# A change to a kernel

A Trainium2 kernel in raw Bass. Each change is traced through the code before it is run; then its result is given, and at the end why.

## The inputs

From the reference program:

~~~python
D_MODEL = 1024
BATCH = 1
SEQ = 1024
DEPTH = 1
DEC_BATCH = 8
DEC_SEQ = 8
PAST_LEN = 8192
PAGE_SIZE = 128
MIX_WIDTH = D_MODEL
WIDTH_A = MIX_WIDTH // 2
WIDTH_B = MIX_WIDTH - WIDTH_A
CHUNK = 128
HEADS_A = 8
HEAD_DIM_A = WIDTH_A // HEADS_A
POOL_WINDOWS = (2, 4, 8, 16)
POOL_GROUPS = len(POOL_WINDOWS)
POOL_GROUP_DIM = WIDTH_B // POOL_GROUPS
POOL_HIST = max(POOL_WINDOWS) - 1
PROJ_WIDTH = 2 * WIDTH_A + WIDTH_B
N_MEM = 256
X_HEADS = 4
X_HEAD_DIM = D_MODEL // X_HEADS
N_EXPERT_GROUPS = 4
EXPERTS_PER_GROUP = 4
N_EXPERTS = N_EXPERT_GROUPS * EXPERTS_PER_GROUP
TOP_K_INNER = 2
D_EXPERT = D_MODEL // 4
EPS = 1e-6
kernel_name = "hymba_gmlp_pool_hmoe_step"
~~~

The reference program's inputs, by name, type and shape:

~~~text
x_prompt: float32 [1, 1024, 1024]
x_sample: float32 [8, 8, 1024]
cache_mem_k: float32 [1, 8, 256, 4, 256]
cache_mem_v: float32 [1, 8, 256, 4, 256]
state_pool: float32 [1, 8, 15, 512]
mem_prompt: float32 [1, 256, 1024]
g_mix: float32 [1, 1024]
w_in: float32 [1, 1024, 1536]
g_v: float32 [1, 512]
w_s: float32 [1, 8, 128, 128]
b_s: float32 [1, 8, 128]
w_pool: float32 [1, 4, 128, 128]
s_pool: float32 [1, 512]
w_out: float32 [1, 1024, 1024]
g_mem: float32 [1024]
g_xattn: float32 [1, 1024]
w_xq: float32 [1, 1024, 1024]
w_xk: float32 [1, 1024, 1024]
w_xv: float32 [1, 1024, 1024]
w_xo: float32 [1, 1024, 1024]
g_ffn: float32 [1, 1024]
w_group: float32 [1, 1024, 4]
b_group: float32 [1, 4]
w_router: float32 [1, 1024, 16]
b_router: float32 [1, 16]
w_gate: float32 [1, 16, 1024, 256]
w_up: float32 [1, 16, 1024, 256]
w_down: float32 [1, 16, 256, 1024]
g_final: float32 [1024]
~~~

## The kernel

This version passes the check below. Parts that the changes do not touch are left out, as marked.

~~~python
from contextlib import ExitStack
import numpy as np
import concourse.bass as bass
from concourse import mybir
F32 = mybir.dt.float32
I32 = mybir.dt.int32
BF16 = mybir.dt.bfloat16
F32R = mybir.dt.float32r
ALU = mybir.AluOpType
ACT = mybir.ActivationFunctionType
AX_X = mybir.AxisListType.X
ds = bass.ds
P = 128
D = 1024
KC = D // P
SEQ = 1024
NB, NL = 8, 8
ROWS_S = NB * NL
NT = SEQ // P + 1
TS = NT - 1
WA = 512
HA, DHA = 8, 64
# ... lines 23 to 26 left out
MC = NM // P
# ... lines 28 to 39 left out
XG = 3
DONE = 3
XS = 6
NLP = P // 4
EARLY = EG
# ... lines 45 to 91 left out
def front_stage(nc, io, keep, base, x1_dram, kt_dram, vt_dram):
    sem = Sems(nc, keep["all"], "f")
    def at(n, s, kb, d=F32):
        return nc.alloc_sbuf_tensor_at("f_" + n, s, d, offset=base + int(kb * KB))
    ps, ident, nhalf, gcol = keep["ps"], keep["ident"], keep["nhalf"], keep["gcol"]
    SLAB = [P, KC, 512]
    win_raw = [at(f"win_raw{i}", SLAB, 32 * i) for i in range(3)]
    win_l = [at(f"win_l{i}", SLAB, 32 * i, F32R) for i in range(3)]
    win_h = [at(f"win_h{i}", SLAB, 32 * i + 16, F32R) for i in range(3)]
    rg_raw = [at(f"rg_raw{i}", SLAB, 96 + 32 * i) for i in range(2)]
    rg_l = [at(f"rg_l{i}", SLAB, 96 + 32 * i, F32R) for i in range(2)]
# ... lines 103 to 109 stand in the diff
    poolT = at("poolT", [P, WA], W + 36)
    wsT = at("wsT", [P, HA, P], W + 38)
# ... lines 112 to 121 stand in the diff
    kT = [at(f"kT{m}", [P, KC, P], W + 4 + 4 * m) for m in range(MC)]
    gmem, gmix = gcol[:, 0:KC], gcol[:, KC:2 * KC]
    rg_src = [io["w_xk"][0], io["w_xk"][1], io["w_xv"][0], io["w_xv"][1], io["w_out"][0], io["w_out"][1]]
    PLACE = [(rg_raw[0], rg_h[0], rg_l[0]), (rg_raw[1], rg_h[1], rg_l[1]), (win_raw[2], win_h[2], win_l[2]),
             (rg_raw[0], rg_h[0], rg_l[0]), (rg_raw[1], rg_h[1], rg_l[1]), (rg_raw[0], rg_h[0], rg_l[0])]
    c_ld, m_ld, wk0_ld, win_ld = sem("c_ld"), sem("m_ld", MC), sem("wk0_ld", 2), sem("win_ld", 3)
    rg_ld, x_ld, mix_ld, band_ld = sem("rg_ld", 2), sem("x_ld", 3), sem("mix_ld"), sem("band_ld")
    rhi_ok, rlo_ok, whi_ok, wlo_ok = (sem(n) for n in ("rhi_ok", "rlo_ok", "whi_ok", "wlo_ok"))
    const_ok, kv_ps, nat_ok, kT_ps, kT_ok = (sem(n) for n in ("const_ok", "kv_ps", "nat_ok", "kT_ps", "kT_ok"))
    k_st, v_st, kT_st, vT_ps, vT_ok = sem("k_st"), sem("v_st", 2), sem("kT_st"), sem("vT_ps"), sem("vT_ok")
    (sq_ok, r_ok, tr_ps, hTh_ok, hT_ok, v_ps, z_ps, u_ps, vg_ok, vsq_ok, vr_ok, v_ok, z_ok,
     u_ok, pool_ps, mix_ps, mixed_ok, poolT_ok, a_ok, y_ps, aT_ps, yh_ok, ah_ok, y_ok, aT_ok, out_ps, x1_ok) = (
        sem(n) for n in ("sq_ok", "r_ok", "tr_ps", "hTh_ok", "hT_ok", "v_ps", "z_ps",
                         "u_ps", "vg_ok", "vsq_ok", "vr_ok", "v_ok", "z_ok", "u_ok", "pool_ps", "mix_ps", "mixed_ok",
                         "poolT_ok", "a_ok", "y_ps", "aT_ps", "yh_ok", "ah_ok", "y_ok", "aT_ok", "out_ps", "x1_ok"))
    x1_st, cv_st, smp_st = sem("x1_st", 3), sem("cv_st"), sem("smp_st")
    WIN = (1, 2, 0)
    ORD = [TS] + list(range(TS))
# ... lines 140 to 149 stand in the diff
            for m in range(MC):
                sp.wait_ge(nat_ok, MC * h + m + 1)
                sp.dma_start(io["mem_k"][m * P:(m + 1) * P, h * 512:(h + 1) * 512], nat[m][h][:, :]).then_inc(k_st, 16)
        def store_v(h):
# ... lines 154 to 169 stand in the diff
        for dst, src in ((bandp[:, :, :], io["bandp"][:, 1]), (w_pool[:, :, :], io["w_pool"]),
                         (gv[:, :], io["g_v"].to_broadcast([P, WA])), (bias[:, :, :], io["bias"]),
# ... lines 172 to 177 stand in the diff
        for m in range(MC):
            sp.wait_ge(kT_ok, m + 1)
            sp.dma_start(kt_dram[:, :, m * P:(m + 1) * P], kT[m][:, :, :]).then_inc(kT_st, 16)
        sp.wait_ge(kv_ps, 6)
        load_win(2)
        store_v(0)
# ... lines 184 to 203 stand in the diff
                sp.dma_start(band[:, :, :], io["band"][:, 1]).then_inc(band_ld, 16)
            if s >= TS:
                start_attention(sp, s - TS)
            sp.wait_ge(x1_ok, 2 * s)
# ... lines 208 to 213 stand in the diff
            sp.wait_ge(x1_st[b], 16 * len(range(b, NT, 3)))
        sp.wait_ge(k_st, 16 * (2 * MC + 1))
# ... lines 216 to 219 left out
    def pool_program(pool):
        pool.memset(ident[:, :], 0.0).then_inc(const_ok, 1)
        pool.memset(nhalf[:, :], -0.5).then_inc(const_ok, 1)
        pool.wait_ge(const_ok, 2)
        pool.affine_select(out=ident[:, :], in_=ident[:, :], compare_op=ALU.not_equal, fill=1.0, base=0,
                           pattern=[[-1, P]], channel_multiplier=1).then_inc(const_ok, 1)
        def rms(c, n, width, ok):
            pool.tensor_scalar(st[:, c + 1:c + 2], st[:, c:c + 1], 1.0 / width, EPS, ALU.mult, ALU.add).then_inc(ok, 1)
            pool.wait_ge(ok, 2 * n + 1)
            pool.tensor_tensor(st[:, c + 2:c + 3], st[:, c + 1:c + 2], nhalf[:, :], ALU.pow).then_inc(ok, 1)
        for m in range(MC):
            pool.wait_ge(sq_ok, m + 1)
            rms(4 * m, m, D, r_ok)
        def x_rms(s):
            pool.wait_ge(sq_ok, MC + s + 1)
            if s >= 2:
                pool.wait_ge(vg_ok, s - 1)
# ... lines 237 to 241 left out
        pool.affine_select(out=wsTs[:, :, :], in_=wsTs[:, :, :], compare_op=ALU.is_ge, fill=0.0, base=0,
                           pattern=[[0, HA], [1, ROWS_S]], channel_multiplier=-1).then_inc(const_ok, 1)
        pool.tensor_tensor(w_pool[:, :, :].rearrange("p g n -> p (g n)"), w_pool[:, :, :].rearrange("p g n -> p (g n)"),
                           mixed[:, :], ALU.mult).then_inc(const_ok, 1)
        pool.affine_select(out=wsT[:, :, :], in_=wsT[:, :, :], compare_op=ALU.is_ge, fill=0.0, base=0,
                           pattern=[[0, HA], [1, P]], channel_multiplier=-1).then_inc(const_ok, 1)
        for s in range(NT):
            if s + 1 < NT:
                x_rms(s + 1)
            pool.wait_ge(vsq_ok, s + 1)
            if s >= 1:
                pool.wait_ge(v_ok, s)
            rms(16, s, WA, vr_ok)
            if s == TS or s == 0:
# ... lines 256 to 259 left out
                if s:
                    pool.dma_start(io["pool_p"], z[s % 2][P - HIST:P, :]).then_inc(smp_st, 16)
# ... lines 262 to 274 stand in the diff
            act.wait_ge(win_ld[i], 32 if i == 2 else 16)
# ... lines 276 to 287 stand in the diff
            act.wait_ge(r_ok, 2 * m + 2)
            if n >= 4:
                act.wait_ge(kT_ps, m + 1)
                act.wait_ge(k_st, 16 * 2 * MC)
# ... lines 292 to 315 stand in the diff
        hi_slab(2)
        square(0)
        hi_win(0)
        natural(2, KVB[2])
# ... lines 320 to 330 stand in the diff
            if s == NT:
                start_attention(act)
            if s >= 1:
# ... lines 334 to 338 left out
                act.copy(poolT[:, :], ps[:, 6, :]).then_inc(poolT_ok, 1)
            if s < NT:
# ... lines 341 to 349 left out
                act.activation(v[:, :], ps[:, 3, :], ACT.Gelu_apprx_tanh, scale=xr(s)).then_inc(vg_ok, 1)
                act.wait_ge(vg_ok, s + 1)
# ... lines 352 to 358 stand in the diff
                act.wait_ge(y_ps, s)
                if s >= 2:
                    act.wait_ge(out_ps, 2 * (s - 1))
                act.copy(cTh[:, KC // 2:KC, :], turned(6)).then_inc(yh_ok, 1)
                act.wait_ge(aT_ps, s)
                act.copy(cTh[:, 0:KC // 2, :], turned(5)).then_inc(ah_ok, 1)
            if s < NT:
                act.wait_ge(u_ps, s + 1)
                if s == 0:
                    act.wait_ge(v_st[1], 16 * MC)
                act.activation(u[:, :], ps[:, 2, :], ACT.Gelu_apprx_tanh, scale=xr(s)).then_inc(u_ok, 1)
                if s + 1 < NT:
                    hi_hT(s + 1)
# ... lines 372 to 380 stand in the diff
        def lo_win(i):
            for c in range(KC):
                dve.wait_ge(whi_ok, KC * i + c + 1)
# ... lines 384 to 401 stand in the diff
        lo_win(0)
        lo_slab(3)
        for m in range(MC):
            dve.wait_ge(kT_ps, m + 1)
            dve.tensor_copy(kT[m][:, :, :], turned2).then_inc(kT_ok, 1)
# ... lines 407 to 413 left out
        lo_slab(4)
        lo_win(2)
        for s in range(NT + 1):
            if s == NT:
                start_attention(dve)
            if s >= 1:
                if s == 1:
                    dve.wait_ge(const_ok, 3 + 2)
# ... lines 422 to 428 left out
                dve.tensor_tensor(u[:, :], u[:, :], mixed[:, :], ALU.mult).then_inc(a_ok, 1)
# ... lines 430 to 434 left out
            if s >= 1:
                dve.wait_ge(yh_ok, s)
                dve.tensor_tensor(cTl[:, KC // 2:KC, :], turned(6), cTh[:, KC // 2:KC, :].bitcast(F32),
                                  ALU.subtract).then_inc(y_ok, 1)
                dve.wait_ge(ah_ok, s)
                dve.tensor_tensor(cTl[:, 0:KC // 2, :], turned(5), cTh[:, 0:KC // 2, :].bitcast(F32),
                                  ALU.subtract).then_inc(aT_ok, 1)
            if s < NT:
# ... lines 443 to 453 left out
                if s == 0:
                    lo_slab(5)
            if s >= 1:
                for h in range(2):
                    dve.wait_ge(out_ps, 2 * (s - 1) + h + 1)
# ... lines 459 to 478 stand in the diff
                    if n == 0:
                        pe.wait_ge(hT_ok, KC * m + c + 1)
                    pe.matmul(ps[:, bank, :], mTh[m][:, c, :], hi[:, c, :], start=(c == 0), stop=False)
# ... lines 482 to 500 stand in the diff
            if s == 0:
                pe.wait_ge(mix_ld, 16 * 9)
                pe.wait_ge(const_ok, 3 + 1)
            if s == 1:
                pe.wait_ge(band_ld, 32)
                pe.wait_ge(const_ok, 3 + 3)
# ... lines 507 to 520 left out
            rows, wt = (P, wsT) if s else (ROWS_S, wsTs)
# ... lines 522 to 525 left out
        def turn_mixed(s):
            pe.wait_ge(poolT_ok, s + 1)
            if s == 0:
                pe.wait_ge(const_ok, 3 + 2)
# ... lines 530 to 534 left out
            for c in range(WA // P):
                last = pe.transpose(ps[:, 5, c * P:(c + 1) * P], u[:, c * P:(c + 1) * P], ident[:, :])
            last.then_inc(aT_ps, 1)
        def out(s):
            pe.wait_ge(aT_ok, s + 1)
            for h in range(2):
# ... lines 541 to 544 left out
                hi, lo = PLACE[4 + h][1:]
                last = split_product(pe, ps[:, 7 if h == 0 else 5, :],
# ... lines 547 to 566 stand in the diff
                last = pe.transpose(ps[:, 6 - 2 * m + c // 4, c % 4 * P:(c % 4 + 1) * P],
                                    nat[m][c // 4][:, c % 4 * P:(c % 4 + 1) * P], ident[:, :])
            last.then_inc(vT_ps, 1)
        for s in range(NT + 1):
# ... lines 571 to 574 left out
            if s < NT:
                pe.wait_ge(hT_ok, 2 * KC + s + 1)
# ... lines 577 to 583 stand in the diff
            if s == NT:
                start_attention(pe, 1)
            if s < NT:
# ... lines 587 to 589 left out
                    pe.wait_ge(vT_ok, MC)
                project(s, 1, 4, z_ps)
# ... lines 592 to 599 stand in the diff
                         smp_st=smp_st, tr_ps=tr_ps, hTh_ok=hTh_ok, hT_ok=hT_ok, sq_ok=sq_ok, r_ok=r_ok, const_ok=const_ok, u_ok=u_ok, yh_ok=yh_ok, junk=junk)
    return sp_program, pool_program, act_program, dve_program, pe_program
def attention_stage(nc, io, keep, base, x1_dram, kt_dram, vt_dram):
# ... lines 603 to 605 left out
    def at(n, s, kb, d=F32):
        return nc.alloc_sbuf_tensor_at("t_" + n, s, d, offset=base + int(kb * KB))
    X, ps, ident, nhalf = (keep[n] for n in ("x", "ps", "ident", "nhalf"))
    gx = keep["gcol"][:, 2 * KC:3 * KC]
# ... lines 610 to 624 left out
    hTh, hTl = ([at(f"hT{n}{i}", [P, KC, P], (160, 12)[i] + (0 if n == "h" else 4), F32R) for i in range(2)] for n in "hl")
    E = at("E", [P, D], 170)
    pTh, pTl = at("pTh", [P, KC, P], 4, F32R), at("pTl", [P, KC, P], 8, F32R)
    junk = [at(f"junk{i}", [P, D], (170, 178)[i], BF16) for i in range(2)]
    st, sm, gxs = keep["ast"], keep["asm"], keep["gxs"]
    wq_ld, wqT_ld, xS_ld, kt_ld, vt_ld, wo_ld = (sem(n) for n in ("wq_ld", "wqT_ld", "xS_ld", "kt_ld", "vt_ld", "wo_ld"))
# ... lines 631 to 637 stand in the diff
         "hS_ok", "qS_ps", "qS_ok", "qT_ps", "qT_ok", "fold_ps", "fh_ok", "fl_ok", "ks_ps", "max_ok",
# ... lines 639 to 641 left out
    turned = lambda b: ps[:, b:b + 2, :].rearrange("p b (c t) -> p (b c) t", t=P)
# ... lines 643 to 650 left out
    def sp_early(sp, part):
        if part == 0:
# ... lines 653 to 655 left out
            sp.wait_ge(F["u_ps"], NT)
            sp.wait_ge(F["x1_st"][0], 16)
            for g in range(2):
                sp.dma_start(xS[g * ROWS_S:(g + 1) * ROWS_S, :], x1_dram[TS * P:TS * P + ROWS_S, :]).then_inc(xS_ld, 16)
# ... lines 660 to 677 left out
    def sp_program(sp):
        def load_x(t, which):
            sp.dma_start(X[:, t, :], x1_dram[t * P:(t + 1) * P, :]).then_inc(x_ld[which], 16)
# ... lines 681 to 696 left out
    def pool_program(pool):
# ... lines 698 to 701 left out
        for n in range(NT):
# ... lines 703 to 708 left out
            if n == 0:
                pool.wait_ge(r_ok, 2 * TH0 + 2)
                pool.wait_ge(F["out_ps"], 2 * NT)
                for g in range(2):
                    rows = slice(g * ROWS_S, (g + 1) * ROWS_S)
                    pool.wait_ge(zero_ok, 6 + 2 + g)
                    pool.tensor_copy(xS2[rows, :], xS[rows, g * 512:(g + 1) * 512]).then_inc(zero_ok, 1)
                pool.wait_ge(zero_ok, 6 + 4)
    def act_early(act):
        act.wait_ge(xS_ld, 32)
        act.wait_ge(sq_ok, TH0)
        act.activation(F["junk"][:, :], xS[:, :], ACT.Square, accum_out=st[:, 0:1]).then_inc(sq_ok, 1)
    def act_program(act, start_routing):
        def square(t):
            act.wait_ge(x_ld[0 if t < 3 else 1 if t < 7 else 2], (48, 64, 16)[0 if t < 3 else 1 if t < 7 else 2])
            act.wait_ge(sq_ok, TH0 + t + 1)
            act.activation(junk[t >= 2][:, :], X[:, t, :], ACT.Square, accum_out=st[:, 4 * t + 4:4 * t + 5]).then_inc(sq_ok, 1)
        def fold_hi(k):
            act.wait_ge(fold_ps, k + 1)
            if k < KC:
                if k == 0:
                    act.wait_ge(zero_ok, 6 + 1)
                act.activation(WKh[:, k, :], wide(fold_bank(k)), ACT.Identity, scale=gxs[:, k:k + 1]).then_inc(fh_ok, 1)
            else:
                if k == KC + 4:
                    act.wait_ge(zero_ok, 6 + 4)
                act.copy(VWh[k - KC][:, :], wide(fold_bank(k))).then_inc(fh_ok, 1)
        def exps(k, bank, out, scale):
            act.wait_ge(nb_ok, k + 1)
            c = XH * (k % 3)
            for h in range(XH):
                last = act.activation(out[:, h * NM:(h + 1) * NM], wide(bank)[:, h * NM:(h + 1) * NM], ACT.Exp,
                                      bias=sm[:, 1, c + h:c + h + 1], scale=scale,
                                      accum_out=sm[:, 2, c + h:c + h + 1])
            last.then_inc(exp_ok, 1)
        def sample_out(n):
# ... lines 745 to 751 stand in the diff
                act.wait_ge(sc_ps, 2 * (t - 1))
            act.copy(hTh[t % 2][:, :, :], turned(0)).then_inc(hTh_ok, 1)
        act.wait_ge(qS_ps, 1)
        act.wait_ge(r_ok, 2 * TH0 + 2)
        act.activation(qS[:, :], ps[:, 1, :], ACT.Identity, scale=st[:, 2:3]).then_inc(qS_ok, 1)
# ... lines 757 to 774 left out
        act.wait_ge(r_ok, 2 * TH0 + 4)
        exps(2, 2, E, st[:, 6:7])
        hi_hT(1)
        for t in range(TS + 1):
            if t >= 1:
# ... lines 780 to 782 left out
                act.copy(pTh[:, :, :], turned(4)).then_inc(pTh_ok, 1)
            if 1 <= t < TS:
                act.wait_ge(tp_ps, 2 + t)
                act.wait_ge(r_ok, 2 * TH0 + 2 * t + 4)
                exps(2 + t, 2, E, st[:, 4 * t + 6:4 * t + 7])
            if 1 <= t and t + 1 < TS:
                hi_hT(t + 1)
            if t + 2 < TS:
                square(t + 2)
# ... lines 792 to 798 stand in the diff
        def fold_lo(k):
            dve.wait_ge(fh_ok, k + 1)
            b = fold_bank(k)
            if k < KC:
                dve.scalar_tensor_tensor(out=WKl[:, k, :], in0=wide(b), scalar=gxs[:, k:k + 1],
                                         in1=WKh[:, k, :].bitcast(F32), op0=ALU.mult, op1=ALU.subtract).then_inc(fl_ok, 1)
            else:
                dve.tensor_tensor(VWl[k - KC][:, :], wide(b), VWh[k - KC][:, :].bitcast(F32), ALU.subtract).then_inc(
                    fl_ok, 1)
        def maxima(k, bank, scores):
            dve.wait_ge(*scores)
            c = XH * (k % 3)
            dve.tensor_reduce(sm[:, 0, c:c + XH], heads(bank), AX_X, ALU.max).then_inc(max_ok, 1)
# ... lines 812 to 814 left out
            else:
                t = k - 2
                dve.wait_ge(r_ok, 2 * TH0 + 2 * t + 4)
# ... lines 818 to 825 left out
        def turned_p(n):
# ... lines 827 to 829 left out
            dve.tensor_copy(pS[:, n, :, :], turned(2 + 2 * n)).then_inc(pS_ok, 1)
# ... lines 831 to 873 left out
        for g in range(2):
            rows, cols = slice(g * ROWS_S, (g + 1) * ROWS_S), slice(g * 512, (g + 1) * 512)
# ... lines 876 to 878 left out
        for t in range(TS + 1):
            if t >= 1:
                dve.wait_ge(pTh_ok, t)
                dve.tensor_tensor(pTl[:, :, :], turned(4), pTh[:, :, :].bitcast(F32), ALU.subtract).then_inc(pT_ok, 1)
# ... lines 883 to 888 left out
            if t == TS - 1:
                scaled(dve, 0)
                scaled(dve, 1)
            if t == TS:
                for n in range(2, XS):
                    scaled(dve, n)
            if t >= 1:
                for h in range(2):
                    if t == TS and h == 1:
                        scaled(dve, XS)
                        scaled(dve, XS + 1)
                    dve.wait_ge(out_ps, 2 * (t - 1) + h + 1)
                    x = X[:, t - 1, h * 512:(h + 1) * 512]
                    dve.tensor_tensor(x, x, ps[:, 6 + h, :], ALU.add).then_inc(x2_ok, 1)
# ... lines 903 to 909 stand in the diff
            last.then_inc(th_ps, 1)
# ... lines 911 to 918 left out
    def pe_program(pe, turn_scaled):
        def fold(k):
# ... lines 921 to 927 left out
            elif k == NF - 1:
                pe.wait_ge(hT_ok, HT0 + 1)
# ... lines 930 to 982 left out
        def turn(t):
            pe.wait_ge(x_ld[0 if t < 3 else 1 if t < 7 else 2], (48, 64, 16)[0 if t < 3 else 1 if t < 7 else 2])
            pe.wait_ge(hT_ok, HT0 + t) if t else pe.wait_ge(fl_ok, 14)
            for c in range(KC):
                last = pe.transpose(ps[:, c // 4, c % 4 * P:(c % 4 + 1) * P], X[:, t, c * P:(c + 1) * P], ident[:, :])
            last.then_inc(th_ps, 1)
# ... lines 989 to 1069 left out
    sb("before", [P, P])
# ... lines 1071 to 1083 left out
    at = n % RING * FC * D
    sp.dma_start(keep["raw"][p][:, at:at + FC * D], io["w_e"][n * P:(n + 1) * P, p * FC * D:(p + 1) * FC * D]).then_inc(
        keep["w_ld"][p], 16)
def routing_stage(nc, io, keep, base, h_dram, acc_dram):
    sem = Sems(nc, keep["all"], "r")
    X, ps, ident, nhalf, xs = (keep[n] for n in ("x", "ps", "ident", "nhalf", "xs"))
    WT, IDX, TAB, GATE = (keep[n] for n in ("wt", "idx", "tab", "gate"))
# ... lines 1091 to 1094 left out
    IDXR, IDXF = keep["idxr"], keep["idxf"]
    ORD = [TS] + list(range(TS))
    gffn, wr, bcol, stack, before, cst, tok, pad, c_ld = (
# ... lines 1098 to 1109 left out
    junk = sb("a", "junk", [P, D], BF16)
    st = sb("a", "st", [P, 4 * NT])
# ... lines 1112 to 1134 left out
    irow_b = sb("a", "irow_b", [P, P], BF16)
    nrow_b, second = sb("a", "nrow_b", [P, K2], BF16), sb("a", "second", [P, K2])
# ... lines 1137 to 1143 stand in the diff
    idx_ok, routed = keep["idx_ok"], keep["routed"]
    fall4 = cst[:, 0:4]
# ... lines 1146 to 1154 left out
    def sp_program(sp):
        def store(n):
            t = ORD[n]
# ... lines 1158 to 1161 left out
        sp.wait_ge(A_["sc_ps"], 2 * TS)
# ... lines 1163 to 1167 left out
        sp.wait_ge(A_["out_ps"], 2 * TS)
# ... lines 1169 to 1176 left out
        sp.dma_start(X[:, TS - 1, :], io["g_final"].to_broadcast([P, D])).then_inc(keep["front"]["c_ld"], 16)
    def pool_program(pool):
        pool.wait_ge(A_["sc_ps"], 2 * TS)
        pool.memset(ones_b[:, :], 1.0).then_inc(ones_ok, 1)
        for n in range(NT):
            pool.wait_ge(sq_ok, SQ0 + n + 1)
            pool.tensor_scalar(st[:, 4 * n + 1:4 * n + 2], st[:, 4 * n:4 * n + 1], 1.0 / D, EPS, ALU.mult,
                               ALU.add).then_inc(r_ok, 1)
            pool.wait_ge(r_ok, 2 * SQ0 + 2 * n + 1)
# ... lines 1186 to 1188 left out
    def square(act, n):
        act.wait_ge(sq_ok, SQ0 + n)
        act.wait_ge(A_["x2_ok"], 2 * n + 1)
        act.activation(junk[:, :], X[:, ORD[n], :], ACT.Square, accum_out=st[:, 4 * n:4 * n + 1]).then_inc(sq_ok, 1)
    def act_early(act):
        act.wait_ge(A_["sc_ps"], 2 * TS)
        for n in range(AHEAD):
            square(act, n)
    def act_program(act):
        def copy_logits(n):
            act.wait_ge(lg_ps, n + 1)
            act.activation(lgT[:, n, :], logit(n), ACT.Identity, bias=bcol[:, :]).then_inc(lgT_ok, 1)
        def store(n):
            act.wait_ge(xs_ok, n + 1)
            act.dma_start(h_dram[ORD[n] * P:(ORD[n] + 1) * P, :], xs[n % XS]).then_inc(h_st[n % XS][0], 16)
        act.wait_ge(c_ld, 16 * keep["routing_loads"])
        for n in range(3):
# ... lines 1206 to 1212 stand in the diff
            if n == 0:
                for q in range(3, XS):
                    store(q)
                square(act, XS + 1)
                act.copy(before_b[:, :], before[:, :]).then_inc(bf_ok, 1)
                act.copy(irow_b[:, :], irow).then_inc(bf_ok, 1)
            if n == 1:
                store(XS)
                square(act, XS + 2)
            if n == 2:
                store(XS + 1)
            if n == NT - 1:
                store(XS + 2)
# ... lines 1226 to 1231 left out
        act.wait_ge(A_["out_ps"], 2 * TS)
        for q, stored in h_st[XS - 2:]:
            act.wait_ge(q, stored + 16)
        for p in range(2):
            act.wait_ge(keep["w_ld"][p], 16)
            act.copy(keep["Wh"][p][:, 0:FC * D], keep["raw"][p][:, 0:FC * D]).then_inc(keep["hi_ok"][p], 1)
# ... lines 1238 to 1240 left out
        act.activation(An[:, 1, :, :], A[:, :, :], ACT.Identity, scale=p1).then_inc(pA_ok, 1)
# ... lines 1242 to 1244 left out
    def turn(pe, n):
        pe.wait_ge(xs_ok, n + 1)
        if n >= 2:
            pe.wait_ge(hT_ok, HT0 + n - 1)
        for c in range(KC):
            last = pe.transpose(ps[:, BT(n).start + c // 4, c % 4 * P:(c % 4 + 1) * P], xs[n % XS][:, c * P:(c + 1) * P],
                                ident[:, :])
        last.then_inc(tr_ps, 1)
# ... lines 1253 to 1296 left out
    def scaled(dve, n):
        dve.wait_ge(r_ok, 2 * SQ0 + 2 * n + 2)
        if n == 0:
            dve.wait_ge(c_ld, 16 * keep["routing_loads"])
# ... lines 1301 to 1307 stand in the diff
    count = [0]
    def then_of(dve):
# ... lines 1310 to 1314 left out
    def dve_program(dve):
# ... lines 1316 to 1332 left out
        v(d4[:, :, :], GL, bcast(m["gmax"][:, :], 4), ALU.subtract).then_inc(d_ok, 1)
# ... lines 1334 to 1435 left out
        last = pe.matmul(out, xl, wh, start=False, stop=(n == len(pairs) - 1))
    return last
def experts_stage(nc, io, keep, h_dram, acc_dram):
# ... lines 1439 to 1441 left out
    def at(n, s, kb, d=F32):
        return nc.alloc_sbuf_tensor_at("e_" + n, s, d, offset=keep["base"] + int(kb * KB))
    ps, ident, IDX, IDXR, IDXF, TAB, GATE, X, st = (
# ... lines 1445 to 1450 left out
    nhalf = keep["nhalf"]
    done, gf = X[:, 4:4 + DONE, :], X[:, TS - 1, :]
    junk = at("junk", [P, D], 172, BF16)
    x_ld, a_ld, y_st, acc_st = sem("x_ld", XG), sem("a_ld"), sem("y_st"), keep["acc_st"]
    g_ld, G0 = keep["front"]["c_ld"], 16
    f_ok, f_st, end_st = sem("f_ok"), sem("f_st"), keep["end_st"]
    sq_ok, r_ok = (keep["front"][n] for n in ("sq_ok", "r_ok"))
    SQ0 = MC + 3 * NT - EARLY
    hi_ok, lo_ok, idx_ok, routed = keep["hi_ok"], sem("lo_ok", 3), keep["idx_ok"], keep["routed"]
    tr_ps, xTh_ok, xT_ok, gu_ps, sg_ok, a_ok, aT_ps, aTh_ok, aT_ok, dn_ps, y_ok = (
        sem(n) for n in ("tr_ps", "xTh_ok", "xT_ok", "gu_ps", "sg_ok", "a_ok", "aT_ps", "aTh_ok", "aT_ok", "dn_ps",
                         "y_ok"))
    turned = ps[:, 0:2, :].rearrange("p b (c t) -> p (b c) t", t=P)
# ... lines 1464 to 1662 left out
    def pe_program(pe, gates):
        def turn(j, like):
            pe.wait_ge(x_ld[j % XG], 16 * (j // XG) + 16)
            if like >= 1:
                pe.wait_ge(xT_ok, j)
            for c in range(KC):
                last = pe.transpose(ps[:, c // 4, c % 4 * P:(c % 4 + 1) * P], xg[:, j % XG, c * P:(c + 1) * P],
                                    ident[:, :])
            last.then_inc(tr_ps, 1)
# ... lines 1672 to 1720 left out
def build(nc, io):
# ... lines 1722 to 1726 left out
    with ExitStack() as ctx:
        sb = lambda c, n, s, d=F32: c.enter_context(nc.sbuf_tensor(n, s, d))
        keep = {"all": ctx}
        keep["ps"] = ctx.enter_context(nc.psum_tensor("ps", [P, 8, 512], F32))
        keep["ident"] = sb(ctx, "ident", [P, P])
        keep["nhalf"] = sb(ctx, "nhalf", [P, 1])
        keep["gcol"] = sb(ctx, "gcol", [P, 4 * KC + NG])
# ... lines 1734 to 1791 left out
def kernel(**inputs):
    import concourse.bacc as bacc
    from concourse.bass_utils import run_bass_kernel_spmd
    np_in = {k: np.asarray(v) for k, v in inputs.items()}
    nc = bacc.Bacc("TRN2", target_bir_lowering=False, num_devices=1, dynamic_dma_scratch_size=4096)
    arrays, io = {}, {}
    def give(name, a):
        a = np.ascontiguousarray(a)
        arrays["in_" + name] = a
        io[name] = nc.dram_tensor("in_" + name, a.shape, mybir.dt.from_np(a.dtype), kind="ExternalInput").ap()
    def chunks(w):
        return w.reshape(w.shape[0] // P, P, w.shape[1]).transpose(1, 0, 2)
    def slabs(w):
        return np.stack([chunks(w[:, n:n + 512]).reshape(P, -1) for n in range(0, w.shape[1], 512)])
    f = np.float32
# ... lines 1807 to 1814 stand in the diff
    for n in ("w_xq", "w_xo"):
        give(n, chunks(np_in[n][0]))
    give("w_xqT", chunks(np_in["w_xq"][0].T))
    for n in ("w_xk", "w_xv", "w_in", "w_out"):
        give(n, slabs(np_in[n][0]))
    give("g_mem", np_in["g_mem"].reshape(1, D))
    give("s_pool", np_in["s_pool"].reshape(1, WA))
    w_s = np_in["w_s"][0]
    give("wsT", w_s.transpose(2, 0, 1))
    wsTs = np.zeros((ROWS_S, HA, ROWS_S), f)
    for b in range(NB):
        wsTs[b * NL:(b + 1) * NL, :, b * NL:(b + 1) * NL] = w_s[:, 0:NL, 0:NL].transpose(2, 0, 1)
    give("wsTs", wsTs)
    band, bandp = banded()
    give("band", band.transpose(1, 0, 2, 3))
# ... lines 1830 to 1852 left out
    give("stack", np.tile(np.eye(NLP, dtype=f)[:, 0:NL2], (P // NLP, 1)))
    give("before", np.triu(np.ones((P, P), f), 1))
    at = np.arange(NE) % RING * FC * D
# ... lines 1856 to 1871 left out
    for n, s in outs:
        io[n] = nc.dram_tensor("out_" + n, s, F32, kind="ExternalOutput").ap().rearrange(views[n])
# ... lines 1874 to 1877 left out
~~~

## The check

Each version is built for the chip and then run in the instruction-level simulator with its race detector on. The run must end, and the outputs must be finite and agree with the reference within bounds. A version can fail by a data race, a semaphore race, a deadlock, NaN or inf, wrong values, a read of memory that it has not written, or a refusal by the build. The simulator fills memory that was never written with NaN and refuses most reads of bytes that still belong to an earlier tile.

## Change 1, to the kernel above

~~~diff
--- before.py
+++ after.py
@@ -103,7 +103,8 @@
     rg_h = [at(f"rg_h{i}", SLAB, 96 + 32 * i + 16, F32R) for i in range(2)]
     W = 160
     xin = at("xin", [P, 3, D], W)
-    hTh, hTl = at("hTh", [P, KC, P], W + 12, F32R), at("hTl", [P, KC, P], W + 16, F32R)
+    hTh = at("hTh", [P, KC, P], W + 12, F32R)
+    xT, hTl = ([at(f"{n}{i}", [P, KC, P], W + (16, 52)[i], d) for i in range(2)] for n, d in (("xT", F32), ("hTl", F32R)))
     cTh, cTl = at("cTh", [P, KC, P], W + 20, F32R), at("cTl", [P, KC, P], W + 24, F32R)
     z = [at(f"z{i}", [P, WA], W + 28 + 2 * i) for i in range(2)]
     u, v = at("u", [P, WA], W + 32), at("v", [P, WA], W + 34)
@@ -112,10 +113,12 @@
     wsTs = at("wsTs", [ROWS_S, HA, ROWS_S], W + 42)
     band, bandp = at("band", [P, NG, P], W + 44), at("bandp", [P, NG, P], W + 46)
     w_pool, gv = at("w_pool", [P, NG, P], W + 48), at("gv", [P, WA], W + 50)
-    junk, junkv = at("junk", [P, D], W + 52, BF16), at("junkv", [P, WA], W + 54, BF16)
-    mixed = at("mixed", [P, WA], W + 55)
-    bias = at("bias", [P, 2, HA], W + 57)
-    st = at("st", [P, 24], W + 57.25)
+    junk = at("junk", [P, D], W + 52, BF16)
+    mixed = at("mixed", [P, WA], W + 56)
+    bias = at("bias", [P, 2, HA], W + 58)
+    st = at("st", [P, 24], W + 58.25)
+    squares, squares_v = ps[:, 0:2, :].rearrange("p b n -> p (b n)"), ps[:, 3, :]
+    memT = [at(f"memT{m}", [P, KC, P], W + (24, 42)[m]) for m in range(MC)]
     mTh = [cTh, at("mTh", [P, KC, P], W + 38, F32R)]
     mTl = [cTl, at("mTl", [P, KC, P], W + 42, F32R)]
     nat = [[z[0], u], [v, poolT]]
@@ -140,10 +143,13 @@
     flat = lambda t: t[:, :, :].rearrange("p c n -> p (c n)")
     turned = lambda b: ps[:, b, :].rearrange("p (c t) -> p c t", t=P)
     turned2 = ps[:, 0:2, :].rearrange("p b (c t) -> p (b c) t", t=P)
+    x_in = lambda s: 32 * (s // 3 + 1) + (16 if s % 3 else 0)
     xr = lambda s: st[:, 10 + 4 * (s % 2):11 + 4 * (s % 2)]
     def sp_program(sp, start_attention):
         def load_x(s):
             sp.dma_start(xin[:, s % 3, :], io["x"][ORD[s] * P:(ORD[s] + 1) * P, :]).then_inc(x_ld[s % 3], 16)
+        def load_xT(s):
+            sp.dma_start(flat(xT[s % 2]), io["xT"][ORD[s]]).then_inc(x_ld[s % 3], 16)
         def load_win(i):
             sp.dma_start(flat(win_raw[i]), io["w_in"][WIN[i]]).then_inc(win_ld[i], 16)
         def store_k(h):
@@ -154,16 +160,19 @@
             for m in range(MC):
                 sp.wait_ge(nat_ok, 4 + MC * h + m + 1)
                 sp.dma_start(io["mem_v"][m * P:(m + 1) * P, h * 512:(h + 1) * 512], nat[m][h][:, :]).then_inc(v_st[h], 16)
+        sp.dma_start(flat(memT[0]), io["memT"][0]).then_inc(m_ld[0], 16)
+        sp.dma_start(gcol[:, :], io["gcol"]).then_inc(c_ld, 16)
+        for c, n, ld in ((0, 2, wk0_ld[0]), (2, 2, wk0_ld[1]), (4, 4, rg_ld[0])):
+            sp.dma_start(rg_raw[0][:, c:c + n, :].rearrange("p c n -> p (c n)"),
+                         rg_src[0][:, c * 512:(c + n) * 512]).then_inc(ld, 16)
+        sp.dma_start(flat(memT[1]), io["memT"][1]).then_inc(m_ld[1], 16)
         for m in range(MC):
-            sp.dma_start(xin[:, 1 + m, :], io["mem"][m * P:(m + 1) * P, :]).then_inc(m_ld[m], 16)
-        sp.dma_start(gcol[:, :], io["gcol"]).then_inc(c_ld, 16)
-        for q in range(2):
-            sp.dma_start(rg_raw[0][:, 4 * q:4 * q + 4, :].rearrange("p c n -> p (c n)"),
-                         rg_src[0][:, q * 2048:(q + 1) * 2048]).then_inc(wk0_ld[q], 16)
+            sp.dma_start(xin[:, 1 + m, :], io["mem"][m * P:(m + 1) * P, :]).then_inc(x_ld[1 + m], 16)
         sp.dma_start(flat(rg_raw[1]), rg_src[1]).then_inc(rg_ld[1], 16)
         sp.dma_start(flat(win_raw[2]), rg_src[2]).then_inc(win_ld[2], 16)
+        load_xT(0)
+        load_win(0)
         load_x(0)
-        load_win(0)
         load_win(1)
         sp.wait_ge(kv_ps, 2)
         sp.dma_start(flat(rg_raw[0]), rg_src[3]).then_inc(rg_ld[0], 16)
@@ -172,6 +181,8 @@
                          (mixed[:, :], io["s_pool"].to_broadcast([P, WA])), (z[1][:, :], io["hist"])):
             sp.dma_start(dst, src).then_inc(mix_ld, 16)
         store_k(0)
+        sp.wait_ge(sq_ok, MC)
+        load_xT(1)
         sp.wait_ge(kv_ps, 4)
         sp.dma_start(flat(rg_raw[1]), rg_src[4]).then_inc(rg_ld[1], 16)
         store_k(1)
@@ -184,20 +195,22 @@
         sp.wait_ge(kv_ps, 8)
         for dst, src in ((wsTs[:, :, :], io["wsTs"]), (band[:, :, :], io["band"][:, 2]), (wsT[:, :, :], io["wsT"])):
             sp.dma_start(dst, src).then_inc(mix_ld, 16)
-        sp.dma_start(flat(rg_raw[0]), rg_src[5]).then_inc(rg_ld[0], 16)
-        store_v(1)
         for m in range(MC):
             sp.wait_ge(vT_ok, m + 1)
             sp.dma_start(vt_dram[:, :, m * P:(m + 1) * P], kT[m][:, :, :]).then_inc(kT_st, 16)
+        store_v(1)
         sp.wait_ge(kT_st, 16 * 2 * MC)
-        for s in (1, 2):
-            load_x(s)
+        load_x(1)
+        sp.dma_start(flat(rg_raw[0]), rg_src[5]).then_inc(rg_ld[0], 16)
+        load_x(2)
         sp.dma_start(io["pool_s"][:, 0:HIST - NL, :], io["state"][:, NL:HIST, :]).then_inc(k_st, 16)
         for s in range(1, NT + 1):
             if s == 1:
                 sp.wait_ge(pool_ps, 1)
                 sp.dma_start(band[:, :, :], io["band"][:, 0]).then_inc(band_ld, 16)
                 sp.dma_start(bandp[:, :, :], io["bandp"][:, 0]).then_inc(band_ld, 16)
+                sp.wait_ge(u_ps, 1)
+                load_xT(2)
             if s == 2:
                 sp.wait_ge(pool_ps, 2)
                 sp.wait_ge(band_ld, 32)
@@ -208,6 +221,8 @@
             sp.dma_start(x1_dram[ORD[s - 1] * P:(ORD[s - 1] + 1) * P, :], xin[:, (s - 1) % 3, :]).then_inc(
                 x1_st[(s - 1) % 3], 16)
             if s + 2 < NT:
+                sp.wait_ge(u_ps, s + 1)
+                load_xT(s + 2)
                 sp.wait_ge(x1_st[(s - 1) % 3], 16 * ((s - 1) // 3 + 1))
                 load_x(s + 2)
         for b in range(3):
@@ -262,13 +277,13 @@
                 else:
                     pool.dma_start(io["pool_s"][:, HIST - NL:HIST, :], z[0][0:ROWS_S, :]).then_inc(smp_st, 16)
     def act_program(act, start_attention):
-        def hi_slab(n):
+        def hi_slab(n, quarters=range(4)):
             raw, hi, _ = PLACE[n]
-            for q in range(4):
+            for q in quarters:
                 if n == 0:
-                    act.wait_ge(wk0_ld[q // 2], 16)
+                    act.wait_ge((wk0_ld[0], wk0_ld[1], rg_ld[0], rg_ld[0])[q], 16)
                 elif q == 0:
-                    act.wait_ge(win_ld[2] if n == 2 else rg_ld[n in (1, 4)], 16 if n < 4 else 32)
+                    act.wait_ge(win_ld[2] if n == 2 else rg_ld[n in (1, 4)], (0, 16, 16, 32, 32, 48)[n])
                 act.copy(hi[:, 2 * q:2 * q + 2, :], raw[:, 2 * q:2 * q + 2, :]).then_inc(rhi_ok, 1)
         def hi_win(i):
             act.wait_ge(c_ld, 16)
@@ -276,12 +291,11 @@
             for c in range(KC):
                 act.activation(win_h[i][:, c, :], win_raw[i][:, c, :], ACT.Identity, scale=gmix[:, c:c + 1]).then_inc(
                     whi_ok, 1)
-        def hi_mem(m):
+        def hi_mem(m, chunks=range(KC)):
             act.wait_ge(c_ld, 16)
-            act.wait_ge(tr_ps, m + 1)
-            for c in range(KC):
-                act.activation(mTh[m][:, c, :], ps[:, 6 * m + c // 4, c % 4 * P:(c % 4 + 1) * P], ACT.Identity,
-                               scale=gmem[:, c:c + 1]).then_inc(hTh_ok, 1)
+            act.wait_ge(m_ld[m], 16)
+            for c in chunks:
+                act.activation(mTh[m][:, c, :], memT[m][:, c, :], ACT.Identity, scale=gmem[:, c:c + 1]).then_inc(hTh_ok, 1)
         def natural(n, bank):
             h, m = n // MC % 2, n % MC
             act.wait_ge(kv_ps, n + 1)
@@ -292,24 +306,31 @@
             act.activation(nat[m][h][:, :], ps[:, bank, :], ACT.Identity, scale=st[:, 4 * m + 2:4 * m + 3]).then_inc(
                 nat_ok, 1)
         def square(s):
-            act.wait_ge(x_ld[s % 3], 16 * (s // 3 + 1))
+            act.wait_ge(x_ld[s % 3], x_in(s))
             act.wait_ge(sq_ok, MC + s)
+            if s == 1:
+                act.wait_ge(kT_ok, MC)
             if s >= 2:
                 act.wait_ge(r_ok, 2 * (MC + s) - 2)
-            act.activation(junk[:, :], xin[:, s % 3, :], ACT.Square,
+            act.activation(squares, xin[:, s % 3, :], ACT.Square,
                            accum_out=st[:, 8 + 4 * (s % 2):9 + 4 * (s % 2)]).then_inc(sq_ok, 1)
         def hi_hT(s):
-            act.wait_ge(tr_ps, MC + s + 1)
+            act.wait_ge(x_ld[s % 3], x_in(s))
             if s:
                 act.wait_ge(u_ps, s)
-            act.copy(hTh[:, :, :], turned2).then_inc(hTh_ok, 1)
-        hi_mem(0)
-        hi_slab(0)
+            act.copy(hTh[:, :, :], xT[s % 2][:, :, :]).then_inc(hTh_ok, 1)
+        act.wait_ge(const_ok, 2)
+        act.activation(st[:, 20:21], nhalf[:, :], ACT.Identity)
+        hi_mem(0, range(4))
+        hi_slab(0, (0, 1))
+        hi_mem(0, range(4, KC))
+        hi_slab(0, (2, 3))
         hi_mem(1)
         for m in range(MC):
+            act.wait_ge(x_ld[1 + m], 16)
             if m:
                 act.wait_ge(sq_ok, m)
-            act.activation(junk[:, :], xin[:, 1 + m, :], ACT.Square, accum_out=st[:, 4 * m:4 * m + 1]).then_inc(sq_ok, 1)
+            act.activation(squares, xin[:, 1 + m, :], ACT.Square, accum_out=st[:, 4 * m:4 * m + 1]).then_inc(sq_ok, 1)
         hi_slab(1)
         natural(0, KVB[0])
         natural(1, KVB[1])
@@ -320,11 +341,11 @@
         natural(3, KVB[3])
         hi_slab(3)
         hi_win(1)
+        hi_hT(0)
         natural(4, KVB[4])
         natural(5, KVB[5])
         natural(6, KVB[6])
         natural(7, KVB[7])
-        hi_hT(0)
         hi_slab(4)
         hi_win(2)
         for s in range(NT + 1):
@@ -352,7 +373,7 @@
                 if s >= 1:
                     act.wait_ge(vsq_ok, s)
                     act.wait_ge(vr_ok, 2 * s)
-                act.activation(junkv[:, :], v[:, :], ACT.Square, accum_out=st[:, 16:17]).then_inc(vsq_ok, 1)
+                act.activation(squares_v, v[:, :], ACT.Square, accum_out=st[:, 16:17]).then_inc(vsq_ok, 1)
                 if s + 1 < NT:
                     square(s + 1)
             if s >= 1:
@@ -372,9 +393,9 @@
                 if s == 0:
                     hi_slab(5)
     def dve_program(dve, start_attention):
-        def lo_slab(n):
+        def lo_slab(n, quarters=range(4)):
             raw, hi, lo = PLACE[n]
-            for q in range(4):
+            for q in quarters:
                 dve.wait_ge(rhi_ok, 4 * n + q + 1)
                 dve.tensor_tensor(lo[:, 2 * q:2 * q + 2, :], raw[:, 2 * q:2 * q + 2, :],
                                   hi[:, 2 * q:2 * q + 2, :].bitcast(F32), ALU.subtract).then_inc(rlo_ok, 1)
@@ -384,18 +405,21 @@
                 dve.scalar_tensor_tensor(out=win_l[i][:, c, :], in0=win_raw[i][:, c, :], scalar=gmix[:, c:c + 1],
                                          in1=win_h[i][:, c, :].bitcast(F32), op0=ALU.mult,
                                          op1=ALU.subtract).then_inc(wlo_ok, 1)
-        def lo_mem(m):
-            for c in range(KC):
-                dve.wait_ge(hTh_ok, KC * m + c // 4 * 4 + 4)
-                dve.scalar_tensor_tensor(out=mTl[m][:, c, :], in0=ps[:, 6 * m + c // 4, c % 4 * P:(c % 4 + 1) * P],
+        def lo_mem(m, chunks=range(KC)):
+            for c in chunks:
+                dve.wait_ge(hTh_ok, KC * m + c + 1)
+                dve.scalar_tensor_tensor(out=mTl[m][:, c, :], in0=memT[m][:, c, :],
                                          scalar=gmem[:, c:c + 1], in1=mTh[m][:, c, :].bitcast(F32), op0=ALU.mult,
                                          op1=ALU.subtract).then_inc(hT_ok, 1)
         def lo_hT(s):
             dve.wait_ge(hTh_ok, 2 * KC + s + 1)
-            dve.tensor_tensor(hTl[:, :, :], turned2, hTh[:, :, :].bitcast(F32), ALU.subtract).then_inc(hT_ok, 1)
+            dve.tensor_tensor(hTl[s % 2][:, :, :], xT[s % 2][:, :, :], hTh[:, :, :].bitcast(F32),
+                              ALU.subtract).then_inc(hT_ok, 1)
         dve.wait_ge(c_ld, 16)
-        lo_mem(0)
-        lo_slab(0)
+        lo_mem(0, range(4))
+        lo_slab(0, (0, 1))
+        lo_mem(0, range(4, KC))
+        lo_slab(0, (2, 3))
         lo_mem(1)
         lo_slab(1)
         lo_slab(2)
@@ -459,20 +483,12 @@
                     half = xin[:, (s - 1) % 3, h * 512:(h + 1) * 512]
                     dve.tensor_tensor(half, half, ps[:, 7 if h == 0 else 5, :], ALU.add).then_inc(x1_ok, 1)
     def pe_program(pe, start_attention):
-        def turn_mem(m):
-            pe.wait_ge(m_ld[m], 16)
-            for c in range(KC):
-                last = pe.transpose(ps[:, 6 * m + c // 4, c % 4 * P:(c % 4 + 1) * P], xin[:, 1 + m, c * P:(c + 1) * P],
-                                    ident[:, :])
-            last.then_inc(tr_ps, 1)
         def slab(n):
             _, hi, lo = PLACE[n]
             for m in range(MC):
                 bank = KVB[2 * n + m]
                 if n == 3:
                     pe.wait_ge(nat_ok, 2)
-                if n == 2:
-                    pe.wait_ge(hT_ok, 2 * KC)
                 for c in range(KC):
                     if m == 0:
                         pe.wait_ge(rlo_ok, 4 * n + c // 2 + 1)
@@ -482,19 +498,12 @@
                     pe.matmul(ps[:, bank, :], mTl[m][:, c, :], hi[:, c, :], start=False, stop=False)
                     last = pe.matmul(ps[:, bank, :], mTh[m][:, c, :], lo[:, c, :], start=False, stop=(c == KC - 1))
                 last.then_inc(kv_ps, 1)
-        def turn(s):
-            pe.wait_ge(x_ld[s % 3], 16 * (s // 3 + 1))
-            pe.wait_ge(hT_ok, 2 * KC + s) if s else pe.wait_ge(kT_ok, MC)
-            for c in range(KC):
-                last = pe.transpose(ps[:, c // 4, c % 4 * P:(c % 4 + 1) * P], xin[:, s % 3, c * P:(c + 1) * P],
-                                    ident[:, :])
-            last.then_inc(tr_ps, 1)
         def project(s, i, bank, done):
             for c in range(KC):
                 if s == 0:
                     pe.wait_ge(wlo_ok, KC * i + c + 1)
                 pe.matmul(ps[:, bank, :], hTh[:, c, :], win_h[i][:, c, :], start=(c == 0), stop=False)
-                pe.matmul(ps[:, bank, :], hTl[:, c, :], win_h[i][:, c, :], start=False, stop=False)
+                pe.matmul(ps[:, bank, :], hTl[s % 2][:, c, :], win_h[i][:, c, :], start=False, stop=False)
                 last = pe.matmul(ps[:, bank, :], hTh[:, c, :], win_l[i][:, c, :], start=False, stop=(c == KC - 1))
             last.then_inc(done, 1)
         def mix(s):
@@ -547,20 +556,19 @@
                                      [((cTh[:, c, :], cTl[:, c, :]), (hi[:, c, :], lo[:, c, :])) for c in range(KC)])
                 last.then_inc(out_ps, 1)
         pe.wait_ge(const_ok, 3)
-        turn_mem(0)
-        turn_mem(1)
         slab(0)
         slab(1)
         slab(2)
         pe.wait_ge(nat_ok, 4)
+        pe.wait_ge(sq_ok, MC + 1)
         for m in range(MC):
-            pe.wait_ge(kT_ok, m) if m else pe.wait_ge(hT_ok, KC)
+            if m:
+                pe.wait_ge(kT_ok, m)
             for c in range(KC):
                 last = pe.transpose(ps[:, c // 4, c % 4 * P:(c % 4 + 1) * P],
                                     nat[m][c // 4][:, c % 4 * P:(c % 4 + 1) * P], ident[:, :])
             last.then_inc(kT_ps, 1)
         slab(3)
-        turn(0)
         for m in range(MC):
             pe.wait_ge(nat_ok, 7 + m)
             for c in range(KC):
@@ -577,7 +585,7 @@
                 if s == 0:
                     pe.wait_ge(nat_ok, 8)
                 else:
-                    pe.wait_ge(vg_ok, s)
+                    pe.wait_ge(vsq_ok, s)
                 project(s, 0, 3, v_ps)
             if s >= 1:
                 turn_mixed(s - 1)
@@ -592,8 +600,6 @@
                 if s >= 1:
                     pe.wait_ge(u_ok, s)
                 project(s, 2, 2, u_ps)
-            if s + 1 < NT:
-                turn(s + 1)
             if s >= 1:
                 out(s - 1)
     keep["front"] = dict(c_ld=c_ld, v_ps=v_ps, z_ps=z_ps, u_ps=u_ps, y_ps=y_ps, aT_ps=aT_ps, out_ps=out_ps, x1_ok=x1_ok, x1_st=x1_st, kT_st=kT_st, cv_st=cv_st,
@@ -631,7 +637,7 @@
     kv_ld, x_ld = sem("kv_ld", 4), sem("x_ld", 3)
     keep["attention_ld"] = [(q, 16 * 4) for q in kv_ld] + [(x_ld[0], 16 * 3), (x_ld[1], 16 * 4)]
     th_ps, hTh_ok, hT_ok, sq_ok, r_ok, zero_ok = (F[n] for n in ("tr_ps", "hTh_ok", "hT_ok", "sq_ok", "r_ok", "const_ok"))
-    TH0, HT0 = MC + NT, 2 * KC + NT
+    TH0, HT0, TR0 = MC + NT, 2 * KC + NT, 0
     (hS_ok, qS_ps, qS_ok, qT_ps, qT_ok, fold_ps, fh_ok, fl_ok, ks_ps, max_ok, nb_ok, exp_ok, inv_ok,
      p_ok, tp_ps, pS_ok, pv_ps, oS_ok, oT_ps, oT_ok, outS_ps, sc_ps, pTh_ok, pT_ok, out_ps,
      x2_ok) = (sem(n) for n in (
@@ -745,7 +751,7 @@
             act.wait_ge(pv_ps, 2)
             act.copy(oS[:, n, :], wide(2 + 2 * n)).then_inc(oS_ok, 1)
         def hi_hT(t):
-            act.wait_ge(th_ps, TH0 + t + 2)
+            act.wait_ge(th_ps, TR0 + t + 2)
             if t == 0:
                 act.wait_ge(tp_ps, 2)
             elif t >= 2:
@@ -792,7 +798,7 @@
             if t == TS - 1:
                 start_routing(act)
     def dve_early(dve):
-        dve.wait_ge(th_ps, TH0 + 1)
+        dve.wait_ge(th_ps, TR0 + 1)
         dve.tensor_tensor(hS[:, :, :], ps[:, 0, :].rearrange("p (c r) -> p c r", r=ROWS_S), bcast(gx, ROWS_S),
                           ALU.mult).then_inc(hS_ok, 1)
     def dve_program(dve, scaled):
@@ -903,7 +909,7 @@
     def pe_early(pe, part):
         if part == 0:
             pe.wait_ge(xS_ld, 32)
-            pe.wait_ge(hT_ok, HT0)
+            pe.wait_ge(sq_ok, TH0)
             for c in range(KC):
                 last = pe.transpose(ps[:, 0, c * ROWS_S:(c + 1) * ROWS_S], xS[0:ROWS_S, c * P:(c + 1) * P],
                                     ident[0:ROWS_S, 0:ROWS_S])
@@ -1137,7 +1143,7 @@
     sec = sb("c", "sec", [P, NTILE])
     ones_ok, h_st = sem("ones_ok"), keep["h_st"]
     sq_ok, r_ok, tr_ps, hT_ok = (keep["front"][n] for n in ("sq_ok", "r_ok", "tr_ps", "hT_ok"))
-    SQ0, HT0 = MC + 2 * NT, 2 * KC + NT + TS
+    SQ0, HT0, TR0 = MC + 2 * NT, 2 * KC + NT + TS, NT
     (xs_ok, lg_ps, lgT_ok, lgt_ps, bf_ok, step_ok, d_ok, e_ok, M_ok, cnt_ps, A_ok, pA_ok, nA_ok, big_ok, idx_ps, G_ok,
      gate_ps) = (sem(n) for n in ("xs_ok", "lg_ps", "lgT_ok", "lgt_ps", "bf_ok", "step_ok", "d_ok", "e_ok", "M_ok", "cnt_ps",
                                   "A_ok", "pA_ok", "nA_ok", "big_ok", "idx_ps", "G_ok", "gate_ps"))
@@ -1206,7 +1212,7 @@
             store(n)
         square(act, XS)
         for n in range(NT):
-            act.wait_ge(tr_ps, SQ0 + n + 1)
+            act.wait_ge(tr_ps, TR0 + n + 1)
             if n >= 2:
                 act.wait_ge(lg_ps, n - 1)
             act.copy(hT[n % 2][:, :, :], ps[:, BT(n), :].rearrange("p b (c t) -> p (b c) t", t=P)).then_inc(hT_ok, 1)
@@ -1301,7 +1307,7 @@
         if n == 2:
             dve.wait_ge(A_["tp_ps"], 2 + TS)
         if n >= XS:
-            dve.wait_ge(tr_ps, SQ0 + n - XS + 1)
+            dve.wait_ge(tr_ps, TR0 + n - XS + 1)
             dve.wait_ge(h_st[n % XS][0], h_st[n % XS][1] + 16)
         dve.scalar_tensor_tensor(out=xs[n % XS], in0=X[:, ORD[n], :], scalar=st[:, 4 * n + 2:4 * n + 3],
                                  in1=gffn[:, :], op0=ALU.mult, op1=ALU.mult).then_inc(xs_ok, 1)
@@ -1807,8 +1813,11 @@
     x = np.zeros((NT * P, D), f)
     x[0:SEQ] = np_in["x_prompt"][0]
     x[SEQ:SEQ + ROWS_S] = np_in["x_sample"].reshape(ROWS_S, D)
+    turned = lambda rows: rows.reshape(-1, P, KC, P).transpose(0, 3, 2, 1).reshape(-1, P, D)
     give("x", x)
+    give("xT", turned(x))
     give("mem", np_in["mem_prompt"][0])
+    give("memT", turned(np_in["mem_prompt"][0]))
     gcol = np.concatenate([np_in[n].reshape(KC, P).T for n in ("g_mem", "g_mix", "g_xattn", "g_ffn")]
                           + [np_in["s_pool"].reshape(NG, P).T], axis=1)
     give("gcol", gcol)
~~~

### Trace

1. Hunks in order.
 - Allocation: `hTh` stays at W+12. `xT0/hTl0` share W+16 and `xT1/hTl1` share W+52. `junkv` goes; `mixed`, `bias`, `st` move up 1 KiB. `squares` is PSUM banks 0-1, `squares_v` bank 3. `memT0` is at W+24, `memT1` at W+42.
 - SP: `memT`, `mem` and `xT` loads, new order, `x_ld` now counts two loads a tile, slab 0 comes in three DMAs.
 - ACT: split slab and mem loops, a warm-up activation, PSUM square outputs, `hi_hT(0)` earlier.
 - DVE: split loops, SBUF sources.
 - PE: `turn_mem` and `turn` removed, waits changed to `sq_ok, MC + 1` and `vsq_ok, s`.
 - Attention and routing: `TR0`. Host: `xT`, `memT`.

2. Byte map with W=160. xin is 160-172, hTh 172-176, xT0 176-180, cTh 180-184, cTl 184-188, z 188-192, u/v/poolT 192-198, wsT 198-202, wsTs 202-204, band 204-206, bandp 206-208, w_pool/gv 208-212, xT1 212-216, mixed 216-218, bias 218, st 218.25 plus 96 bytes. Within the front stage only `junk` (212-214) meets xT1. Does anything in front write it? The squares no longer do. `act_early` writes it after `xS_ld, 32`, whose DMA waits `u_ps, NT`, so every `hTl[1]` read is over. The top rises from 217.34 to 218.34 KiB over `base`. The limit looks close, but `base` is in left-out lines, so the total cannot be formed.

3. Host layout. `reshape(-1, P, KC, P).transpose(0, 3, 2, 1)` gives [tile, p, c, row] = x[row, c*128+p]. That is what a transpose of chunk c put in PSUM. The destination is [128, 1024] on both sides.

4. Mem path. `memT[0]` is exactly mTl[0]'s bytes (cTl), `memT[1]` exactly mTl[1]'s. ACT waits `m_ld[m]`, writes mTh chunk c and increments `hTh_ok`. DVE waits `KC*m + c + 1`, then subtracts in place. For m=0, c=0 that is 1; for c=7 it is 8; for m=1, c=7 it is 16. The split loops keep the count order on both engines. A two-tensor DVE op has no 2-port mode, so exact in-place overlap is harmless. wsTs and band overwrite 202-206 only after `kv_ps, 8`.

5. Slab 0 and its siblings. Quarters 0-3 wait wk0_ld[0], wk0_ld[1], rg_ld[0], rg_ld[0], matching chunks 0-1, 2-3, 4-7. rg_ld[0] then reaches 32 (source 3) and 48 (source 5); rg_ld[1] reaches 16 and 32. The tuple (0,16,16,32,32,48) agrees. Source 3 is issued after `kv_ps, 2`, so the wait for 16 is already past.

6. `x_ld` counts. x_ld[0] has xT(0) and x(0): 32, and `x_in(0)` is 32. x_ld[1] has mem 16, then xT(1) and x(1): 48, and `x_in(1)` is 48. x_ld[2] likewise. x_in(4)=80, x_in(8)=112: 16 plus three pairs. Can xT(1) satisfy the mem wait of 16? `sp.wait_ge(sq_ok, MC)` precedes it, after both mem squares. Tile waits always ask for the full total, so two DMAs in flight on one semaphore do not mislead.

7. xT reuse. load_xT(2) waits `u_ps, 1`; load_xT(3) in trip s=1 waits `u_ps, 2`; the last, load_xT(8), in trip 6, waits `u_ps, 7`, meaning project(6) is over. `u_ps` follows the third project, and the Trainium skill's TensorE page states that matmuls complete in program order, so all hTl[s%2] reads are done. ACT's and DVE's reads of xT are earlier in that chain. hTh is still guarded by `u_ps, s`.

8. Does this close a cycle? ACT trip 1 reaches square(2), needing xT(2), which needs `pool_ps, 1` and `u_ps, 1`. The latter is from PE trip 0; mix's call site is left out, but pool_ps was already a wait ahead of this SP trip. ACT trip 2 reaches square(3), needing x1_ok 2 and u_ps 2, both of trip 1. The middle trips repeat this distance. At the start, square(0) needs only unconditional loads, and PE's wait for it follows slab(2), which square(0) does not need. square(1) needs x(1), which needs vT_ok, v stores and kT_st; the printed parts of these depend on naturals that ACT has already issued.

9. Moved store. `store_v(1)` now follows the vT_ok waits. ACT's u write of s=0 waits `v_st[1]`, and PE's vT transposes need only nat_ok 7 and 8, so no loop appears.

10. Banks 0-1. The mem squares chain on sq_ok and square(0) waits sq_ok 2. PE's kT transposes wait `sq_ok, MC + 1`=3, then DVE reads, and square(1) waits `kT_ok, MC`. Later squares wait each other. Attention's first write to bank 0 waits `sq_ok, TH0`=11, which is square(8). The output is fp32, so legal for ScalarE in PSUM. `KVB` is left out; the removed waits were for the old mem transposes in 0-1 and 6-7, which are gone.

11. kT overwrites xin[1..2] at 164-172. The mem rows are read only by squares now, and kT's writes sit behind sq_ok 3. x(1) and x(2) load after kT_st 64.

12. Bank 3. ACT reads it into v, waits vg_ok, then writes squares_v. PE's next project(s,0) waits `vsq_ok, s`: at s=1 the first square, at s=8 the eighth. After s=8, is PE's attention work ordered behind the ninth? mix(8) consumes v, made from the statistic after vsq_ok 9; its exact wait is left out, yet that data dependency was needed before.

13. DVE's residual write into xin must follow the square's read. r_ok follows sq_ok and the v activation's scale comes from it, so out and x1 come after.

14. Warm-up. `const_ok` 2 means both memsets, since affine_select waits for 2 itself. nhalf is written. st column 20 is outside 0-7, 8-15 and 16-18 and is not read in printed lines.

15. Removed tr_ps increments. Front now adds 0, attention early adds 1 and its eight turns bring 9=NT. Attention waits 1 and t+2; routing waits NT+n+1. Both agree. `hT_ok` still counts 16+9, so HT0 holds.

16. Attention part 0 lost `hT_ok, HT0`. xS_ld already follows `u_ps, NT`, which needs hT_ok 25, so nothing is lost.

17. Weighing: no printed access is left unordered and every count agrees. The riskiest new access is the square output in banks 0-1 beside the kT transposes, closed by `pe.wait_ge(sq_ok, MC + 1)` and `act.wait_ge(kT_ok, MC)`. What remains is the 1 KiB growth against an unseen `base`, and attention tiles in left-out lines. The forecast is a pass.

Verdict before the run: it passes the check (chance of passing: 77 in 100).

### Result

The version passed the check. It also gave the right result on a Trainium2 chip.

## Why change 1 passed

A near version failed with a semaphore race:

~~~text
SemaphoreRace: Activation (I-2645) waits for semaphore $126 f_x_ld1 >= 16, which can be met by SP (I-240) (incremented it to 16) and also by SP (I-248) (incremented it to 32): on hardware the wait may pass after either.
~~~

From that version to this one:

~~~diff
--- before.py
+++ after.py
@@ -175,5 +175,4 @@
         load_x(0)
         load_win(1)
-        load_xT(1)
         sp.wait_ge(kv_ps, 2)
         sp.dma_start(flat(rg_raw[0]), rg_src[3]).then_inc(rg_ld[0], 16)
@@ -183,4 +182,6 @@
             sp.dma_start(dst, src).then_inc(mix_ld, 16)
         store_k(0)
+        sp.wait_ge(sq_ok, MC)
+        load_xT(1)
         sp.wait_ge(kv_ps, 4)
         sp.dma_start(flat(rg_raw[1]), rg_src[4]).then_inc(rg_ld[1], 16)
~~~

The weak point is the reuse of `x_ld`. `x_ld[1]` now carries three kinds of load: the mem tile to 16, then `xT(1)` and `x(1)`, so that `x_in(1)` is 48. ACT reads the mem rows after only `act.wait_ge(x_ld[1 + m], 16)`.

The printed version puts `sp.wait_ge(sq_ok, MC)` before `load_xT(1)`. `sq_ok` reaches 2 only after both mem squares, so the second increment cannot exist while that wait is open.

The near version issued `load_xT(1)` straight after `load_win(1)`, with no such wait. The message names `f_x_ld1 >= 16`, met by I-240 (to 16) or I-248 (to 32). These are likely the mem load and the `xT(1)` load.

The deciding rule is the message's: a wait must not be one that either of two increments can meet. The Trainium skill's DMA page gives the cause: up to 16 engines finish separately, so increments of two DMAs in flight on one semaphore mix.

The later pairs share a semaphore safely, because `x_in(s)` asks for the total of both. `xT(2)` on `x_ld[2]` comes later still, behind `pool_ps, 1` and `u_ps, 1`.

The trace in hindsight. The forecast was right, and step 6 decided it: it asked whether `xT(1)` could satisfy the mem wait of 16 and closed it with `sp.wait_ge(sq_ok, MC)`, the very line the near version lacks. Step 17 ranked the bank 0-1 squares as riskier, but no run shown tests that.

The run settles the doubts left open: the space above the unseen `base` (step 2), the bank assignment in the unseen `KVB` (step 10), the unseen call site of mix (step 8) and its unseen wait (step 12). Those steps rested partly on left-out lines.

To carry over. When a change adds a DMA to a semaphore that already has a wait for a smaller count, check that the new DMA is issued only after that wait has been passed or after the increments it counts have arrived, or that the wait asks for the total of every DMA that may be in flight.
